# A change to a kernel

A Trainium2 kernel in raw Bass. Each change is traced through the code before it is run; then its result is given, and at the end why.

## The inputs

From the reference program:

~~~python
D_MODEL = 2048
BATCH = 1
SEQ = 512
DEPTH = 2
N_EVEN = (DEPTH + 1) // 2
N_ODD = DEPTH // 2
RWKV_WIDTH = D_MODEL // 2
RWKV_HEAD = 64
RWKV_HEADS = RWKV_WIDTH // RWKV_HEAD
RWKV_LORA = 64
S5_WIDTH = D_MODEL // 2
S5_GROUP = 16
S5_GROUPS = S5_WIDTH // S5_GROUP
S5_STATE = 64
A_IN = 4 * RWKV_WIDTH + 2 * RWKV_LORA
B_IN = 2 * S5_WIDTH
EVEN_IN = A_IN + B_IN
EVEN_MIX = RWKV_WIDTH + S5_WIDTH
MLA_HEADS = 16
QK_NOPE = 128
QK_ROPE = 64
V_HEAD = 128
Q_LORA = 512
KV_LORA = 512
MLA_WIDTH = MLA_HEADS * V_HEAD
ODD_IN = Q_LORA + KV_LORA + QK_ROPE + MLA_WIDTH
ROPE_BASE = 10000.0
Q_BLOCK = 128
NORM_EPS = 1e-6
LNX_EPS = 64e-5
kernel_name = 'hybrid_rwkv7_s5_mla_trunk'
~~~

The reference program's inputs, by name, type and shape:

~~~text
x: float32 [1, 512, 2048]
c: float32 [1, 2048]
positions: int32 [1, 512]
ev_ada_w: float32 [1, 2048, 6144]
ev_ada_b: float32 [1, 6144]
ev_norm_pre: float32 [1, 2048]
ev_norm_post: float32 [1, 2048]
ev_w_in: float32 [1, 2048, 6272]
ev_mu: float32 [1, 4224]
ev_w0: float32 [1, 1024]
ev_w2: float32 [1, 64, 1024]
ev_a0: float32 [1, 1024]
ev_a2: float32 [1, 64, 1024]
ev_k_k: float32 [1, 1024]
ev_k_a: float32 [1, 1024]
ev_r_k: float32 [1, 1024]
ev_lnx_g: float32 [1, 1024]
ev_lnx_b: float32 [1, 1024]
ev_lam_re: float32 [1, 64, 64]
ev_lam_im: float32 [1, 64, 64]
ev_log_dt: float32 [1, 64]
ev_b_re: float32 [1, 64, 64, 16]
ev_b_im: float32 [1, 64, 64, 16]
ev_c_re: float32 [1, 64, 16, 64]
ev_c_im: float32 [1, 64, 16, 64]
ev_d: float32 [1, 1024]
ev_glu_w: float32 [1, 1024, 1024]
ev_glu_b: float32 [1, 1024]
ev_w_out: float32 [1, 2048, 2048]
od_ada_w: float32 [1, 2048, 6144]
od_ada_b: float32 [1, 6144]
od_norm_pre: float32 [1, 2048]
od_norm_post: float32 [1, 2048]
od_w_in: float32 [1, 2048, 3136]
od_q_norm: float32 [1, 512]
od_w_q_up: float32 [1, 512, 3072]
od_kv_norm: float32 [1, 512]
od_w_kv_up: float32 [1, 512, 4096]
od_w_out: float32 [1, 2048, 2048]
~~~

## The kernel

This version passes the check below. Parts that the changes do not touch are left out, as marked.

~~~python
import concourse.bass as bass
from concourse import mybir
from contextlib import ExitStack
import numpy as np
F32 = mybir.dt.float32
F32R = mybir.dt.float32r
ALU = mybir.AluOpType
ACT = mybir.ActivationFunctionType
AX = mybir.AxisListType
P = 128
D = 2048
L = 512
KT = D // P
TT = L // P
W = D // 2
FT = W // P
HN = 64
CH = 64
NC = L // CH
LEVELS = 6
DECAY = float(np.exp(-0.5))
# ... lines 22 to 30 left out
SAFE_TURN = 6.283185
EPS = 1e-6
LNX_EPS = 64e-5
# ... lines 34 to 40 stand in the diff
P_IN1 = P_OUT0 + 16
P_UP = P_IN1 + 1 + 12 * 2
P_OUT1 = P_UP + 16
# ... lines 44 to 51 left out
class Chain:
    def __init__(self, eng, sem):
        self.eng, self.sem, self.base, self.n = eng, sem, 0, 0
# ... lines 55 to 59 left out
    def wait(self):
        self.eng.wait_ge(self.sem, self.base + self.n)
    def enter(self, i, per, first=0):
        self.saved, self.per = self.base + self.n, per
        self.base, self.n = i * per + (self.saved - first * per), 0
    def leave(self, turns):
        assert self.n == self.per, (self.n, self.per)
        self.base, self.n = self.saved + turns * self.per, 0
# ... lines 68 to 138 left out
def trunk(nc, A, out):
    ctx = ExitStack()
    with ctx:
# ... lines 142 to 144 left out
        top = [start]
        def sb(name, shape, dt=F32):
            size = 4
            for n in shape[1:]:
                size *= n
            here = top[0]
            top[0] += (size + 31) // 32 * 32
            assert top[0] <= start + slab_bytes, (name, top[0] - start - slab_bytes)
            return nc.alloc_sbuf_tensor_at(name, shape, dt, offset=here)
        def sem(name):
            return ctx.enter_context(nc.semaphore(name))
# ... lines 156 to 161 left out
        h1_d = dram("h1_d", [L, D])
        u_d = dram("u_d", [L, W])
        raw = [sb(f"raw{s}", [P, PIECE]) for s in range(2)]
        whi = [sb(f"whi{s}", [P, PIECE], F32R) for s in range(2)]
        wlo = [sb(f"wlo{s}", [P, PIECE], F32R) for s in range(2)]
        cols = sb("cols", [P, NCOLS])
        ident = sb("ident", [P, P])
        ones = sb("ones", [P, P])
        csilu = sb("csilu", [P, 16])
        modc = [sb(f"modc{i}", [P, 32]) for i in range(2)]
        small = sb("small", [P, 16])
# ... lines 173 to 179 stand in the diff
        lo_in = sb("lo_in", [P, L])
        shift = sb("shift", [P, 2, L + 1])
        res = [sb(f"res{s}", [P, 2, L]) for s in range(2)]
        ures = [sb(f"ures{s}", [P, TT, 256]) for s in range(2)]
# ... lines 184 to 192 stand in the diff
        blk1 = sb("blk1", [P, P])
        starts = sb("starts", [P, L])
        tri = sb("tri", [P, 3 * CH])
# ... lines 196 to 208 left out
        here = top[0]
# ... lines 210 to 212 left out
        top[0] = here
# ... lines 214 to 217 left out
        top[0] = keep2
# ... lines 219 to 244 left out
        top[0] = keep2
# ... lines 246 to 249 left out
        top[0] = keep2
        x6 = sb("x6", [P, TT, D])
        y6 = sb("y6", [P, TT, D])
        ztmp6 = sb("ztmp6", [P, 2, L])
        assert top[0] <= keep + 80 * 1024
        top[0] = keep2
# ... lines 256 to 260 left out
        here = top[0]
# ... lines 262 to 265 left out
        assert top[0] <= keep + 80 * 1024
        top[0] = here
        probs = [sb(f"probs{a}", [P, TT, L]) for a in range(2)]
        qn, qp, key9 = ([sb(f"{n}{a}", [P, L]) for a in range(2)] for n in ("qn", "qp", "key"))
        v9 = sb("v9", [P, TT, 2 * P])
        assert top[0] <= keep + 80 * 1024
        top[0] = keep + 144 * 1024
# ... lines 273 to 277 left out
        ps = [ctx.enter_context(nc.psum_tensor(f"ps{i}", [P, 512], F32)) for i in range(8)]
        def col(name, i, n=1):
            o = COLS[name][0]
            return cols[:, o + i:o + i + n]
        def rcol(name, i, j=0, step=1, rows=slice(0, P)):
            o, n = COLS[name]
            return cols[rows, o:o + n // step * step].rearrange("p (a b) -> p a b", b=step)[:, i, j:j + 1]
        raw_full = [sem(f"raw_full{s}") for s in range(2)]
# ... lines 286 to 295 stand in the diff
        proj_out = sem("proj_out")
        mixed = sem("mixed")
        res_stored = [sem(f"res_stored{s}") for s in range(2)]
# ... lines 299 to 327 left out
        def load_piece(sp, k, n):
            s = n % 2
            if isinstance(k, int) and k == 0 and n < 2:
                pass
            else:
                sp.wait_ge(hi_ready, k * 2 + (n - 1))
                sp.wait_ge(lo_ready, k * 2 + (n - 1))
            sp.dma_start(raw[s][:, :], A["ws"][k + n // 2, s]).then_inc(raw_full[s], 16)
        def split_hi(act, k, n):
            s = n % 2
            act.wait_ge(raw_full[s], k * 16 + (n // 2 + 1) * 16)
            if not (isinstance(k, int) and k == 0 and n < 2):
                act.wait_ge(piece_used, k * 2 + (n - 1))
            act.activation(whi[s][:, :], raw[s][:, :], ACT.Copy).then_inc(hi_ready, 1)
        def split_lo(pool, k, n):
            s = n % 2
            pool.wait_ge(hi_ready, k * 2 + (n + 1))
            pool.tensor_tensor(wlo[s][:, :], raw[s][:, :], whi[s][:, :].bitcast(F32),
                               ALU.subtract).then_inc(lo_ready, 1)
        def piece_ready(pe, k, n):
            pe.wait_ge(hi_ready, k * 2 + (n + 1))
            pe.wait_ge(lo_ready, k * 2 + (n + 1))
# ... lines 350 to 384 stand in the diff
                sp.wait_ge(u_stored[s], 32)
            for name, buf in (("blk1", blk1), ("starts", starts), ("tri", tri), ("corner", corner)):
                sp.dma_start(buf[...], A[name]).then_inc(mask_in, 16)
            with sp.Fori(0, FT // 2) as k:
                sp.wait_ge(phase_over, k * 3 + 6)
                for u in range(2):
                    sp.dma_start(rkv[u][:, :, :], mixed_d.rearrange("(a b) u p t -> b u p a t", a=4)
                                 [k, u, :, 0:3]).then_inc(pair_in[u], 16)
                    sp.dma_start(lora[u][:, :, :], A["lora"][k, u]).then_inc(pair_in[u], 16)
# ... lines 394 to 396 left out
            for buf, src in ((swap, "swap"), (sign, "sign"), (expo, "expo"), (count, "count"),
                             (lam, "lam"), (bc, "bc")):
                sp.dma_start(buf[...], A[src]).then_inc(s5_in, 16)
            sp.dma_start(d_row[:, :, :].rearrange("p g q -> p (g q)"),
                         A["d"].partition_broadcast(GP)).then_inc(s5_in, 16)
# ... lines 402 to 408 left out
            with sp.Fori(0, FT - 1) as b:
# ... lines 410 to 418 left out
                  .then_inc(sgt_in[n], 16)
            sp.dma_start(mix_tiles[:, 0:FT, :], mix_d[0:4].rearrange("a u p t -> p (a u) t"))\
              .then_inc(mix_in, 16)
# ... lines 422 to 431 stand in the diff
                load_piece(sp, k, P_OUT0 + 2)
                load_piece(sp, k, P_OUT0 + 3)
            sp.wait_ge(h_ready, 1)
            sp.dma_start(h1_d.rearrange("(a p) d -> p a d", p=P), x6[:, :, :]).then_inc(h_stored, 16)
            sp.wait_ge(phase_over, 3 * 9)
            sp.wait_ge(h_stored, 16)
            sp.dma_start(pos[:, :], A["pos"].partition_broadcast(P)).then_inc(rope_in, 16)
            sp.dma_start(rope_c[:, :], A["rope_c"]).then_inc(rope_in, 16)
            sp.dma_start(fold[:, :], A["fold"]).then_inc(rope_in, 16)
            sp.dma_start(neg_tri[:, :], A["neg_tri"]).then_inc(rope_in, 16)
            load_piece(sp, 0, P_IN1 + 2)
            with sp.Fori(0, 12) as k:
                load_piece(sp, k, P_IN1 + 3)
                load_piece(sp, k, P_IN1 + 4)
            with sp.Fori(0, 8) as k:
                load_piece(sp, k, P_UP + 2)
                load_piece(sp, k, P_UP + 3)
            sp.wait_ge(mix_split, 2 * KT)
            sp.dma_start(x6[:, :, :], h1_d.rearrange("(a p) d -> p a d", p=P)).then_inc(h_in, 16)
            with sp.Fori(0, 7) as k:
                load_piece(sp, k, P_OUT1 + 2)
                load_piece(sp, k, P_OUT1 + 3)
            sp.wait_ge(h_ready, 2)
            sp.dma_start(out[0].rearrange("(a p) d -> p a d", p=P), x6[:, :, :]).then_inc(h_stored, 16)
            sp.wait_ge(h_stored, 32)
        @block.gpsimd
        def _(pool):
            pool.memset(ones[:, :], 1.0).then_inc(consts_set, 1)
            with pool.Fori(0, N_PIECES // 2) as k:
                split_lo(pool, k, 0)
                split_lo(pool, k, 1)
# ... lines 463 to 484 stand in the diff
                        act.wait_ge(z_ready, KT * layer + k - 1)
# ... lines 486 to 492 stand in the diff
            act.wait_ge(piece_used, 1)
            act.activation(shift[:, 0, 1:257], ps[7][:, 0:256], ACT.Copy).then_inc(proj_out, 1)
            act.activation(shift[:, 0, 257:], ps[7][:, 256:], ACT.Copy).then_inc(proj_out, 1)
# ... lines 496 to 498 left out
            def copy_group(k, u):
# ... lines 500 to 504 left out
                act.activation(shift[:, 1, 1:], ps[2 * u + 1][:, :], ACT.Copy).then_inc(proj_out, 1)
            def store_group(k, u, silu):
                act.wait_ge(mixed, k * 2 + (u + 2))
                if silu:
                    ch(act.activation(res[u][:, :, :], res[u][:, :, :], ACT.Silu))
                    ch.wait()
                act.dma_start(mixed_d[k * 2 + u].rearrange("j p t -> p j t"),
                              res[u][:, :, :]).then_inc(res_stored[u], 16)
            with act.Fori(0, 6) as k:
                ch.enter(k, 2)
# ... lines 515 to 517 left out
                ch.leave(6)
            with act.Fori(6, 8) as k:
                ch.enter(k, 4, 6)
# ... lines 521 to 524 left out
            def u_group(k, u, first):
# ... lines 526 to 534 left out
                o.then_inc(proj_out, 1)
                ch.wait()
                act.wait_ge(proj_out, k * 2 + (u + 3))
# ... lines 538 to 542 left out
            for k in range(10, 12):
                for u in range(2):
# ... lines 545 to 550 left out
                    act.activation(res[u][:, 1, :], ps[5 + 2 * u][:, :], ACT.Silu).then_inc(proj_out, 1)
                    ch.wait()
                    act.wait_ge(proj_out, k * 2 + (u + 3))
# ... lines 554 to 557 left out
            with act.Fori(0, FT // 2) as k:
# ... lines 559 to 599 left out
                for u in range(2):
                    act.wait_ge(y_centred, k * 2 + (u + 1))
                    act.activation(sq[u][:, :], cum[u][:, :], ACT.Square).then_inc(y_squared, 1)
# ... lines 603 to 659 left out
            for n in range(4):
# ... lines 661 to 664 left out
                ch(act.activation(gsig[u][:, 0, :], ps[2 * u][:, :], ACT.Sigmoid, bias=col("glub", 2 * n)))
                act.activation(gsig[u][:, 1, :], ps[2 * u + 1][:, :], ACT.Sigmoid,
                               bias=col("glub", 2 * n + 1)).then_inc(glu_out, 1)
            def out_group(layer, k, u, last=False):
                first = (P_OUT0, P_OUT1)[layer] + 2 * u + 2
                if not last:
                    for h in range(2):
                        split_hi(act, k * 2, first + h)
                act.wait_ge(piece_used, k * 4 + first)
                for t in range(TT):
# ... lines 675 to 677 left out
                    ch(o) if t < TT - 1 else o.then_inc(out_read, 1)
            def out_stage(layer):
                act.wait_ge(mix_split, KT * (layer + 1))
                act.sem_inc(out_read, 2)
                with act.Fori(0, 3) as k:
                    ch.enter(k, 6)
                    for u in range(2):
                        out_group(layer, k, u)
                    ch.leave(3)
# ... lines 687 to 689 left out
                ch.wait()
                for t in range(TT):
                    ch(act.activation(zl[:, 4 * t:4 * t + 4, :].rearrange("p a b -> p (a b)"),
                                      y6[:, t, :], ACT.Square, accum_out=small[:, t:t + 1]))
                ch.wait()
                act.activation(small[:, 4:8], small[:, 0:4], ACT.Sqrt, bias=EPS,
# ... lines 696 to 702 stand in the diff
            act.wait_ge(rope_sine, 1)
            act.activation(r1[:, :], r1[:, :], ACT.Sin, scale=SAFE_TURN).then_inc(rope_sine, 1)
            for h in range(3):
                split_hi(act, 0, P_IN1 + h)
            act.sem_inc(in1_read, 2)
# ... lines 708 to 713 left out
            with act.Fori(0, 2) as k:
                ch.enter(k, 2)
# ... lines 716 to 718 left out
                ch.leave(2)
            with act.Fori(0, 4) as k:
                ch.enter(k, 2)
# ... lines 722 to 724 left out
                ch.leave(4)
            over(act, 10)
            for i in range(8):
                if i >= 2:
                    act.wait_ge(c_summed, i - 1)
                act.activation((r1, r2)[i % 2][:, :], cq[:, i, :], ACT.Square).then_inc(c_squared, 1)
# ... lines 731 to 735 left out
            act.sem_inc(a_act, aj.total("act"))
            with act.Fori(0, H // 2) as k:
# ... lines 738 to 750 left out
                for a in range(2):
                    for b in range(TT):
                        i, w = TT * a + b, (b + 1) * P
                        act.wait_ge(max_ready, k * 8 + (i + 1))
                        p = job(("s", a, b))
                        act.activation(probs[a][:, b, 0:w], p[:, 0:w], ACT.Exp, scale=SCALE,
                                       bias=stat[:, 0, i:i + 1],
                                       accum_out=stat[:, 1, i:i + 1]).then_inc(a_act, 1)
            over(act, 11)
            out_stage(1)
            over(act, 12)
        @block.tensor
# ... lines 763 to 779 stand in the diff
                    if k >= 2:
                        pe.wait_ge(z_scaled, KT * layer + k - 1)
                    for t in range(TT):
                        last = pe.transpose(ps[2 + k % 2][:, t * P:(t + 1) * P],
                                            xt[:, t, k * P:(k + 1) * P], ident[:, :])
                    last.then_inc(x_turned, 1)
            def half_tile(bank, s, h, j, width, wide):
                for kk in range(wide):
                    k = h * wide + kk
                    o = kk * width + j * P
                    hi, lo = whi[s][:, o:o + P], wlo[s][:, o:o + P]
                    for n, (a, b) in enumerate(((hi, zh), (hi, zl), (lo, zh))):
                        last = pe.matmul(bank, a, b[:, k, :], start=(k == 0 and n == 0),
                                         stop=(k == KT - 1 and n == 2))
                return last
            def group(k, n, b):
                for h in range(2):
                    piece_ready(pe, k, n + h)
                    for j in range(2):
# ... lines 799 to 814 stand in the diff
                    for h in range(2):
                        piece_ready(pe, k * 2, 2 * u + 1 + h)
                        s = (1 + h) % 2
                        for t in range(TT):
                            for kk in range(8):
                                kt = h * 8 + kk
                                hi, lo = (w[s][:, kk * 256:(kk + 1) * 256] for w in (whi, wlo))
                                for n, (a, b) in enumerate(((zh, hi), (zl, hi), (zh, lo))):
                                    last = pe.matmul(ps[4 - 4 * u + t][:, 0:256],
                                                     a[:, kt, t * P:(t + 1) * P], b,
                                                     start=(kt == 0 and n == 0),
                                                     stop=(kt == KT - 1 and n == 2))
                        last.then_inc(piece_used, 1)
            with pe.Fori(10, 12) as k:
                for u in range(2):
# ... lines 830 to 836 stand in the diff
                def has_read(*keys):
                    for who, count in (("dve", r_dve), ("act", r_act)):
                        reads = [rj.reads(x) for x in keys if rj.reader(x) == who]
# ... lines 840 to 1009 left out
            def out_gemm(layer, first_piece):
                with pe.Fori(0, 4) as k:
                    for u in range(2):
                        pe.wait_ge(out_read, k * 2 + (10 * layer + u + 1))
                        for h in range(2):
                            pe.wait_ge(mix_split, KT * layer + FT * (h + 1))
# ... lines 1016 to 1030 left out
            pe.wait_ge(z_ready, 2 * KT)
            over(pe, 9)
            piece_ready(pe, 0, P_IN1)
            half_tile(ps[7][:, :], P_IN1 % 2, 0, 0, P, KT).then_inc(piece_used, 1)
# ... lines 1035 to 1046 left out
            with pe.Fori(0, H // 2) as k:
                def read9(*keys):
                    for who, count in (("dve", a_dve), ("act", a_act)):
                        turn = aj.total(who)
                        reads = [turn + aj.reads(x) for x in keys if aj.reader(x) == who]
                        if reads:
                            pe.wait_ge(count, k * turn + max(reads))
# ... lines 1054 to 1097 left out
                for a in range(2):
                    for b in range(TT):
                        w, q = (b + 1) * P, slice(b * P, (b + 1) * P)
                        p = bank9(("s", a, b), ("qn", a), ("qp", a), ("key", a))
                        first = pe.matmul(p[:, 0:w], qn[a][:, q], key9[a][:, 0:w], start=True, stop=False)
                        if a == 0 and b == 0:
                            first.then_inc(piece_used, 1)
# ... lines 1105 to 1108 left out
                def turn_probs(i):
                    a, b = divmod(i, TT)
# ... lines 1111 to 1116 left out
                def weigh(i):
                    a, b = divmod(i, TT)
# ... lines 1119 to 1124 left out
                    if b == TT - 1:
# ... lines 1126 to 1131 left out
            over(pe, 11)
            out_gemm(1, P_OUT1)
            over(pe, 12)
# ... lines 1135 to 1166 stand in the diff
                ch.wait()
                for t in range(TT):
                    o = dve.tensor_scalar(xt[:, t, :], xt[:, t, :], small[:, 8 + t:9 + t], None,
                                          ALU.mult)
                    if t < TT - 1:
                        ch(o)
                ch.wait()
                o.then_inc(x_normed, 1)
            def split_z(layer, ztmp):
                for k in range(KT):
                    dve.wait_ge(z_scaled, KT * layer + k + 1)
                    ch(dve.tensor_copy(zh[:, k, :], ztmp[:, k % 2, :]))
# ... lines 1179 to 1193 stand in the diff
            ch(dve.memset(acc[:, :, :], 0.0))
            ch.wait()
            def mix(j, out_ap, mu, o_inc=None):
                ch(dve.tensor_tensor(out_ap, shift[:, j, 0:L], shift[:, j, 1:], ALU.subtract))
                ch.wait()
                return dve.scalar_tensor_tensor(out_ap, out_ap, mu, shift[:, j, 1:],
                                                ALU.mult, ALU.add)
            dve.wait_ge(proj_out, 2)
            mix(0, lo_in[:, :], col("mu", 32)).then_inc(mixed, 1)
            def mix_group(k, u, first):
                dve.wait_ge(proj_out, k * 2 + (u + 3))
                if not first:
# ... lines 1206 to 1224 stand in the diff
                    dve.memset(b[u][:, :, :], 0.0).then_inc(state_zero, 1)
                ch(dve.memset(ra[u][:, :, :], 0.0))
                ch(dve.memset(grow[u][:, :, 0:1], 1.0))
            ch.wait()
            dve.wait_ge(state_zero, 6)
            dve.wait_ge(mask_in, 64)
            def rwkv_turn(k):
# ... lines 1232 to 1237 left out
                for u in range(2):
                    b = read(("norm", u))
                    ch(dve.tensor_scalar(root[u][:, :], b[:, :], 1e-24, None, ALU.max))
                    ch.wait()
                    dve.sem_inc(norm_max, 1)
                    dve.sem_inc(r_dve, 1)
                for u in range(2):
                    dve.wait_ge(r_act, k * rj.total("act") + rj.reads(("decay", u)))
                    ch(dve.tensor_scalar(cum[u][:, :], cum[u][:, :], -DECAY, None, ALU.mult))
                    ch.wait()
                    dve.tensor_tensor_scan(cum[u][:, :], starts[:, :], cum[u][:, :], 0.0,
                                           ALU.mult, ALU.add).then_inc(cum_done, 1)
                for u in range(2):
# ... lines 1251 to 1256 left out
                    ch.wait()
# ... lines 1258 to 1261 left out
                    ch.wait()
# ... lines 1263 to 1265 left out
                    ch.wait()
                    dve.sem_inc(bonus_in, 1)
                for u in range(2):
# ... lines 1269 to 1271 left out
                    for h in range(2):
                        rows, blk = slice(64 * h, 64 * h + 64), slice(64 * h, 64 * h + 64)
# ... lines 1274 to 1280 left out
                    ch.wait()
                    dve.sem_inc(operands, 1)
# ... lines 1283 to 1323 left out
                for u in range(2):
# ... lines 1325 to 1327 left out
                    ch.wait()
                    dve.sem_inc(r_dve, 1)
                    dve.sem_inc(y_centred, 1)
                for u in range(2):
# ... lines 1332 to 1334 left out
                    ch.wait()
                    ch(dve.tensor_tensor(y, y, root[u][:, :], ALU.mult))
                    ch.wait()
                    ch(dve.tensor_scalar(y, y, rcol("lnxg", k, u, 2), rcol("lnxb", k, u, 2),
                                         ALU.mult, ALU.add))
                    ch.wait()
                    ch(dve.tensor_tensor(y, y, bonus[u][:, :], ALU.add))
                    ch.wait()
# ... lines 1343 to 1348 left out
            def do(ins):
                ch(ins)
                ch.wait()
# ... lines 1352 to 1383 left out
            dve.sem_inc(s5_angle, 1)
# ... lines 1385 to 1411 left out
            def s5_turn(b):
# ... lines 1413 to 1422 left out
                dve.sem_inc(s5_angle, 1)
# ... lines 1424 to 1427 left out
                def outer(o, first, powers_n, one, two):
# ... lines 1429 to 1436 left out
                    ch.wait()
# ... lines 1438 to 1449 left out
                ch.wait()
# ... lines 1451 to 1453 left out
                dve.sem_inc(kpad_ready, 1)
# ... lines 1455 to 1461 left out
                flat = lambda ap: ap.rearrange("p g c -> p (g c)")
                dve.wait_ge(s_act, b * sj.total("act") + sj.reads("v"))
                ch(dve.tensor_tensor(flat(t5a[:, :, :]), p[:, :], flat(sinc[:, :, :]), ALU.mult))
                ch.wait()
                dve.sem_inc(s_dve, 1)
# ... lines 1467 to 1470 left out
                dve.sem_inc(x_ready, 1)
# ... lines 1472 to 1474 left out
                ch.wait()
                dve.sem_inc(s_dve, 1)
# ... lines 1477 to 1479 left out
                dve.sem_inc(x_ready, 1)
# ... lines 1481 to 1486 left out
            def split_tiles(first, n, tile, done):
                for i in range(n):
                    ch(dve.tensor_copy(zh[:, first + i, :], tile(i)))
                    ch.wait()
                    dve.tensor_tensor(zl[:, first + i, :], tile(i), zh[:, first + i, :].bitcast(F32),
                                      ALU.subtract).then_inc(done, 1)
# ... lines 1493 to 1504 left out
            dve.wait_ge(piece_used, P_GLU + 4)
            split_tiles(FT, FT, lambda i: mix_tiles[:, FT + i, :], mix_split)
            def add_residual(layer):
                dve.wait_ge(root_done, 2 * layer + 2)
                ch(dve.reciprocal(small[:, 8:12], small[:, 4:8]))
                ch.wait()
# ... lines 1511 to 1516 left out
                ch.wait()
                dve.sem_inc(h_ready, 1)
# ... lines 1519 to 1528 left out
            dve.sem_inc(angle, 1)
# ... lines 1530 to 1549 left out
            dve.sem_inc(a_dve, aj.total("dve"))
            dve.sem_inc(o_read, 2)
            def attention_turn(k):
# ... lines 1553 to 1558 left out
                for i in range(10):
                    if i < 8:
# ... lines 1561 to 1565 left out
                        dve.sem_inc(max_ready, 1)
# ... lines 1567 to 1590 left out
            split_tiles(0, KT, lambda i: sg1[:, i, :], mix_split)
            add_residual(1)
            over(dve, 12)
def arrange(i):
    f = lambda n: np.ascontiguousarray(i[n])
    def groups(w, rows, width):
        n = w.shape[1] // width
        w = w.reshape(rows // P, P, n, width).transpose(2, 1, 0, 3)
        return w.reshape(-1, P, rows // P * width)
    def halves(g):
        n = g.shape[0]
        return g.reshape(n, P, 2, PIECE).transpose(0, 2, 1, 3).reshape(2 * n, P, PIECE)
    w0 = f("ev_w_in")[0]
    a_in = 4 * W + 128
    pieces = [groups(w0[:, 4 * W:a_in], D, P),
              halves(groups(np.concatenate([w0[:, :4 * W], w0[:, a_in:]], 1), D, 256)),
              groups(f("ev_glu_w")[0], W, 256),
              halves(groups(f("ev_w_out")[0], D, 256))]
    w1 = f("od_w_in")[0]
    pe = w1[:, 1024:1088]
    pe_both = np.concatenate([pe, pe[:, 32:], pe[:, :32]], 1)
    pieces += [groups(pe_both, D, P),
               halves(groups(np.concatenate([w1[:, :1024], w1[:, 1088:]], 1), D, 256))]
    q = f("od_w_q_up")[0].reshape(512, 16, 192)
    q = np.concatenate([q, q[:, :, 160:192], q[:, :, 128:160]], 2)
    kv = f("od_w_kv_up")[0].reshape(512, 16, 256)
    for hp in range(8):
        pieces.append(groups(q[:, 2 * hp:2 * hp + 2].reshape(512, 512), 512, 512))
        k2 = kv[:, 2 * hp:2 * hp + 2, :128].reshape(512, 256)
        v2 = kv[:, 2 * hp:2 * hp + 2, 128:].reshape(512, 256)
        pieces.append(groups(np.concatenate([k2, v2], 1), 512, 512))
# ... lines 1622 to 1628 stand in the diff
           "lnxg": f("ev_lnx_g")[0], "lnxb": f("ev_lnx_b")[0], "glub": f("ev_glu_b")[0],
           "pre1": f("od_norm_pre")[0], "ab1": f("od_ada_b")[0, :2 * D],
           "qn": f("od_q_norm")[0], "kvn": f("od_kv_norm")[0]}
    cols = np.concatenate([vec[n].reshape(k, P).T for n, k in VECTORS], 1)
    return {
        **lora_and_masks(f), **s5_layout(f),
        "ws": ws.reshape(N_PIECES // 2, 2, P, PIECE), "ada": np.ascontiguousarray(ada.transpose(0, 1, 3, 2, 4)),
        "cols": np.ascontiguousarray(cols), "ident": np.eye(P, dtype=np.float32),
        "rows": np.stack([f("ev_ada_b")[0, 2 * D:], f("ev_norm_post")[0],
                          f("od_ada_b")[0, 2 * D:], f("od_norm_post")[0]]),
        "x": f("x")[0], **rotary_layout(), "pos": f("positions")[0],
    }
def rotary_layout():
    i = np.arange(P)
    freq = np.float32(1) / np.float32(10000) ** ((2 * (i % 32)).astype(np.float32) / np.float32(64))
    sign = np.where(i < 64, 0, np.where(i < 96, -1, 1))
    return {"rope_c": np.stack([freq, sign], 1).astype(np.float32),
            "fold": (i[:, None] % 64 == i[None] % 64).astype(np.float32),
            "neg_tri": np.where(i[None] > i[:, None], -1e30, 0).astype(np.float32)}
def lora_and_masks(f):
    w2, a2 = (f(n)[0].reshape(64, FT // 2, 2, P).transpose(1, 2, 0, 3) for n in ("ev_w2", "ev_a2"))
    zero = np.zeros_like(w2)
    lora = np.stack([np.concatenate([w2, zero], 2), np.concatenate([zero, a2], 2)], 3)
    i = np.arange(P)
    head, t = i // CH, i % CH
    tri = np.concatenate([t[:, None] <= np.arange(CH)[None],
                          (head[:, None] == head[None]) & (t[:, None] < t[None])], 1)
    corner = np.stack([(i[:, None] // (2 * m) == i[None] // (2 * m)) & (i[:, None] // m % 2 == 1)
                       & (i[None] // m % 2 == 0) for m in (2 ** n for n in range(LEVELS))], 1)
    return {"lora": lora, "tri": tri.astype(np.float32), "corner": corner.astype(np.float32),
            "blk1": (head[:, None] == head[None]).astype(np.float32),
            "starts": np.tile((np.arange(L) % CH != 0).astype(np.float32), (P, 1))}
def s5_layout(f):
# ... lines 1662 to 1670 left out
    return {"lam": np.ascontiguousarray(lam), "bc": np.ascontiguousarray(bc), "swap": swap,
            "sign": np.stack([half, -half], 1), "expo": np.tile(expo, (P, 1)),
            "count": np.tile(np.arange(C8, dtype=np.float32), (P, 1)), "d": f("ev_d")[0]}
# ... lines 1674 to 1687 left out
~~~

## The check

Each version is built for the chip and then run in the instruction-level simulator with its race detector on. The run must end, and the outputs must be finite and agree with the reference within bounds. A version can fail by a data race, a semaphore race, a deadlock, NaN or inf, wrong values, a read of memory that it has not written, or a refusal by the build. The simulator fills memory that was never written with NaN and refuses most reads of bytes that still belong to an earlier tile. The race detector takes semaphore waits and drains, with what follows from them, as order. Queue order serves between TensorE's matmuls and transposes, except in the row-tile case below; on another engine it does not order a compute instruction's write after an earlier compute instruction's read, whatever the distance. It also counts as data races, when nothing orders them, two engines on one PSUM bank and 32-partition quadrant, reads included; two matmuls from different row tiles of one tiling mode into one bank and quadrant; and two Pool instructions in which different Q7 cores both read or both write the same 16 partitions, the cores being counted from each operand's start partition. A wait on an engine's compute instruction covers its earlier compute instructions. Most reads of SBUF or PSUM bytes last written under another tensor's name are refused, padding included.

## Change 1, to the kernel above

~~~diff
--- before.py
+++ after.py
@@ -34,7 +34,7 @@
 H = 16
 SCALE = 192 ** -0.5
 PIECE = 2048
-QUARTER = 3 * D // 4
+A_SLOTS = 8
 P_IN0 = 0
 P_GLU = P_IN0 + 1 + 24 * 2
 P_OUT0 = P_GLU + 4
@@ -173,7 +173,6 @@
         gp = [sb("gp0", [P, D]), None]
         keep = top[0]
         xt = sb("xt", [P, TT, D])
-        post_b = sb("post_b", [P, D])
         top1 = top[0]
         top[0] = keep
         gp[1] = sb("gp1", [P, D])
@@ -184,9 +183,15 @@
         assert top[0] <= top1
         keep2 = keep + (D + L) * 4
         top[0] = top1
+        post_b = sb("post_b", [P, D])
+        acc = sb("acc", [P, 3, D])
+        here = top[0]
         ztmp = sb("ztmp", [P, 2, L])
-        acc = sb("acc", [P, 4, QUARTER])
-        ada = [sb(f"ada{s}", [P, QUARTER]) for s in range(2)]
+        top[0] = here
+        ada2 = [sb(f"ada2_{s}", [P, D]) for s in range(2)]
+        here = top[0]
+        ada1 = [sb(f"ada1_{s}", [P, D]) for s in range(A_SLOTS)]
+        top[0] = here
         zh = sb("zh", [P, KT, L], F32R)
         zl = sb("zl", [P, KT, L], F32R)
         top[0] = keep2
@@ -286,10 +291,12 @@
         hi_ready, lo_ready, piece_used = sem("hi_ready"), sem("lo_ready"), sem("piece_used")
         phase_over = sem("phase_over")
         dve_chain, act_chain = sem("dve_chain"), sem("act_chain")
-        cols_in, ident_in, x_in, gb_in = sem("cols_in"), sem("ident_in"), sem("x_in"), sem("gb_in")
+        cols_in, ident_in, x_in, gb_in, gp1_in = (sem(n) for n in (
+            "cols_in", "ident_in", "x_in", "gb_in", "gp1_in"))
         consts_set, csilu_set = sem("consts_set"), sem("csilu_set")
-        ada_full = [sem(f"ada_full{s}") for s in range(2)]
-        ada_used = sem("ada_used")
+        ada1_full = [sem(f"ada1_full{s}") for s in range(A_SLOTS)]
+        ada2_full = [sem(f"ada2_full{s}") for s in range(2)]
+        ada1_used, ada2_used = sem("ada1_used"), sem("ada2_used")
         acc_ready, mod_sums, mod_ready = sem("acc_ready"), sem("mod_sums"), sem("mod_ready")
         x_normed, x_turned, z_scaled = sem("x_normed"), sem("x_turned"), sem("z_scaled")
         z_ready, root_done = sem("z_ready"), sem("root_done")
@@ -350,35 +357,54 @@
         def over(eng, n):
             eng.drain().then_inc(phase_over, 1)
             eng.wait_ge(phase_over, 3 * n)
-        def load_ada(sp, layer, k, q):
-            s = q % 2
-            if not (isinstance(k, int) and k == 0 and q < 2 and layer == 0):
-                sp.wait_ge(ada_used, k * 4 + (64 * layer + q - 1))
-            sp.dma_start(ada[s][:, :], A["ada"][layer, k, q]).then_inc(ada_full[s], 16)
+        def ada1_piece(k, n):
+            return A["ada"][0].rearrange("(a b) t p f -> a b t p f", b=4)[k, n // 2, n % 2]
+        def ada2_first(k, u):
+            return (k * 8 + 4 * u) if isinstance(k, int) and k < 2 else k * 6 + (4 + 3 * u)
+        def ada2_piece(k, u, q):
+            if isinstance(k, int) and k < 2:
+                return A["ada"][0, 8 * k + 4 * u + q, 2]
+            return A["ada"].rearrange("l (a b) t p f -> (l a) b t p f", b=2)[k + (KT // 2 - 2), u, q]
         @block.sync
         def _(sp):
             sp.dma_start(cols[:, :], A["cols"]).then_inc(cols_in, 16)
             sp.dma_start(ident[:, :], A["ident"]).then_inc(ident_in, 16)
-            for q in range(4):
-                load_ada(sp, 0, 0, q)
+            for n in range(2):
+                sp.dma_start(ada1[n][:, :], ada1_piece(0, n)).then_inc(ada1_full[n], 16)
             sp.dma_start(xt[:, :, :], A["x"].rearrange("(a p) d -> p a d", p=P)).then_inc(x_in, 16)
-            with sp.Fori(1, KT) as k:
-                for q in range(4):
-                    load_ada(sp, 0, k, q)
+            for n in range(2, A_SLOTS):
+                sp.dma_start(ada1[n][:, :], ada1_piece(0, n)).then_inc(ada1_full[n], 16)
+            with sp.Fori(1, 2 * KT // A_SLOTS) as k:
+                for n in range(A_SLOTS):
+                    sp.wait_ge(ada1_used, k * A_SLOTS + (n + 1 - A_SLOTS))
+                    sp.dma_start(ada1[n][:, :], ada1_piece(k, n)).then_inc(ada1_full[n], 16)
             load_piece(sp, 0, 0)
             load_piece(sp, 0, 1)
+            sp.dma_start(gp[0][:, :], A["rows"][0].partition_broadcast(P)).then_inc(gb_in, 16)
+            sp.dma_start(post_b[:, :], A["rows"][1].partition_broadcast(P)).then_inc(gb_in, 16)
             load_piece(sp, 0, 2)
             sp.wait_ge(phase_over, 3)
+            sp.dma_start(gp[1][:, :], A["rows"][2].partition_broadcast(P)).then_inc(gp1_in, 16)
+            def group_pieces(k, adas):
+                for u in range(2):
+                    load_piece(sp, k * 2, 2 * u + 3)
+                    load_piece(sp, k * 2, 2 * u + 4)
+                    for q in range(adas):
+                        m = ada2_first(k, u)
+                        s = (4 * u + q if adas == 4 else 3 * u + q) % 2
+                        if not (isinstance(k, int) and k == 0 and u == 0 and q < 2):
+                            sp.wait_ge(ada2_used, m + (q - 1))
+                        sp.dma_start(ada2[s][:, :], ada2_piece(k, u, q)).then_inc(ada2_full[s], 16)
+            for k in range(2):
+                group_pieces(k, 4)
+            with sp.Fori(2, 10) as k:
+                group_pieces(k, 3)
+            sp.wait_ge(mod_ready, 2)
             sp.dma_start(post_b[:, :], A["rows"][3].partition_broadcast(P)).then_inc(gb_in, 16)
-            sp.dma_start(gp[1][:, :], A["rows"][2].partition_broadcast(P)).then_inc(gb_in, 16)
-            with sp.Fori(0, KT) as g:
-                load_piece(sp, g, 3)
-                load_piece(sp, g, 4)
-                for q in range(4):
-                    load_ada(sp, 1, g, q)
-            with sp.Fori(KT, (P_GLU - 1) // 2) as g:
-                load_piece(sp, g, 3)
-                load_piece(sp, g, 4)
+            group_pieces(10, 0)
+            load_piece(sp, 11 * 2, 3)
+            load_piece(sp, 11 * 2, 4)
+            load_piece(sp, 11 * 2, 5)
             sp.wait_ge(phase_over, 6)
             for s in range(2):
                 sp.wait_ge(res_stored[s], 16 * 10)
@@ -422,10 +448,10 @@
             load_piece(sp, 0, P_GLU + 2)
             load_piece(sp, 0, P_GLU + 3)
             for n in range(2, 4):
+                load_piece(sp, 0, P_GLU + 2 + n)
                 sp.wait_ge(glu_mixed, n - 1)
                 sp.dma_start(sgt[n % 2][:, :, :], sgate_d[n].rearrange("j p t -> p j t"))\
                   .then_inc(sgt_in[n % 2], 16)
-                load_piece(sp, 0, P_GLU + 2 + n)
             sp.wait_ge(glu_mixed, 4)
             sp.dma_start(x6[:, :, :], A["x"].rearrange("(a p) d -> p a d", p=P)).then_inc(h_in, 16)
             with sp.Fori(0, 8) as k:
@@ -463,22 +489,19 @@
         @block.scalar
         def _(act):
             ch = Chain(act, act_chain)
-            act.dma_start(post_b[:, :], A["rows"][1].partition_broadcast(P)).then_inc(gb_in, 16)
-            act.dma_start(gp[0][:, :], A["rows"][0].partition_broadcast(P)).then_inc(gb_in, 16)
             act.wait_ge(cols_in, 16)
             act.activation(csilu[:, :], col("c", 0, 16), ACT.Silu).then_inc(csilu_set, 1)
-            def norm_stage(layer, xt, ztmp):
+            def norm_stage(layer, xt, ztmp, squares):
                 if layer == 0:
                     act.wait_ge(x_in, 16)
                 else:
                     act.wait_ge(h_ready, 1)
                 for t in range(TT):
-                    ch(act.activation(zl[:, 4 * t:4 * t + 4, :].rearrange("p a b -> p (a b)"), xt[:, t, :],
-                                      ACT.Square, accum_out=small[:, t:t + 1]))
+                    ch(act.activation(squares[t], xt[:, t, :], ACT.Square, accum_out=small[:, t:t + 1]))
                 ch.wait()
                 act.activation(small[:, 4:8], small[:, 0:4], ACT.Sqrt, bias=EPS,
                                scale=1.0 / D).then_inc(root_done, 1)
-                act.wait_ge(mod_ready, layer + 1)
+                act.wait_ge(mod_ready, 2 * layer + 1)
                 for k in range(KT):
                     act.wait_ge(x_turned, KT * layer + k + 1)
                     if k >= 2:
@@ -486,7 +509,7 @@
                     act.activation(ztmp[:, k % 2, :], ps[2 + k % 2][:, :], ACT.Identity,
                                    bias=modc[layer][:, k:k + 1],
                                    scale=modc[layer][:, 16 + k:17 + k]).then_inc(z_scaled, 1)
-            norm_stage(0, xt, ztmp)
+            norm_stage(0, xt, ztmp, [w[:, :] for w in (*whi, *wlo)])
             split_hi(act, 0, 0)
             over(act, 1)
             split_hi(act, 0, 1)
@@ -696,7 +719,8 @@
                                scale=1.0 / D).then_inc(root_done, 1)
             out_stage(0)
             over(act, 8)
-            norm_stage(1, x6, ztmp6)
+            norm_stage(1, x6, ztmp6, [zl[:, 4 * t:4 * t + 4, :].rearrange("p a b -> p (a b)")
+                                      for t in range(TT)])
             over(act, 9)
             act.wait_ge(angle, 1)
             act.activation(r2[:, :], r1[:, :], ACT.Sin, scale=SAFE_TURN / 2).then_inc(rope_sine, 1)
@@ -763,17 +787,17 @@
         def _(pe):
             pe.wait_ge(ident_in, 16)
             pe.wait_ge(consts_set, 1)
-            def mod_sums_of(layer):
-                pe.wait_ge(acc_ready, layer + 1)
+            def column_sums():
                 flat = acc[:, :, :].rearrange("p a b -> p (a b)")
                 for j in range(32):
                     last = pe.matmul(ps[0][:, j:j + 1], flat[:, j * P:(j + 1) * P], ones[:, 0:1],
                                      start=True, stop=True)
+                return last
+            def gate_sums():
                 for j in range(4):
-                    last = pe.matmul(ps[4 + j][:, :], ones[:, :],
-                                     flat[:, 2 * D + 512 * j:2 * D + 512 * (j + 1)],
+                    last = pe.matmul(ps[4 + j][:, :], ones[:, :], acc[:, 2, 512 * j:512 * (j + 1)],
                                      start=True, stop=True)
-                last.then_inc(mod_sums, 1)
+                return last
             def turn_x(layer, xt):
                 pe.wait_ge(x_normed, layer + 1)
                 for k in range(KT):
@@ -799,16 +823,22 @@
                         last = half_tile(ps[b + j][:, :], (n + h) % 2, h, j, 256, 8)
                     last.then_inc(piece_used, 1)
                 return last
-            mod_sums_of(0)
+            pe.wait_ge(acc_ready, 1)
+            column_sums().then_inc(mod_sums, 1)
             turn_x(0, xt)
             pe.wait_ge(z_ready, KT)
             over(pe, 1)
             piece_ready(pe, 0, 0)
             half_tile(ps[7][:, :], 0, 0, 0, P, KT).then_inc(piece_used, 1)
-            with pe.Fori(0, 8) as k:
-                for u in range(2):
-                    pe.wait_ge(proj_out, k * 2 + (u + 1))
-                    group(k * 2, 2 * u + 1, 2 * u)
+            for first, end in ((0, 2), (2, 8)):
+                with pe.Fori(first, end) as k:
+                    for u in range(2):
+                        pe.wait_ge(proj_out, k * 2 + (u + 1))
+                        group(k * 2, 2 * u + 1, 2 * u)
+                if first == 0:
+                    pe.wait_ge(acc_ready, 2)
+                    gate_sums().then_inc(mod_sums, 1)
+            pe.wait_ge(mod_ready, 2)
             with pe.Fori(8, 10) as k:
                 for u in range(2):
                     pe.wait_ge(proj_out, k * 2 + (u + 1))
@@ -830,7 +860,9 @@
                     pe.wait_ge(proj_out, k * 2 + (u + 1))
                     group(k * 2, 2 * u + 1, 4 + 2 * u)
             pe.wait_ge(proj_out, 2 + 24)
-            mod_sums_of(1)
+            pe.wait_ge(acc_ready, 3)
+            column_sums()
+            gate_sums().then_inc(mod_sums, 1)
             over(pe, 2)
             pe.wait_ge(mask_in, 64)
             with pe.Fori(0, FT // 2) as k:
@@ -1135,32 +1167,49 @@
         @block.vector
         def _(dve):
             ch = Chain(dve, dve_chain)
-            ch(dve.memset(acc[:, :, :], 0.0))
+            ch(dve.memset(acc[:, 0:2, :], 0.0))
             dve.wait_ge(csilu_set, 1)
             ch.wait()
-            def add_ada(layer, k, q):
-                dve.wait_ge(ada_full[q % 2], k * 32 + (512 * layer + 16 * (q // 2) + 16))
-                dve.scalar_tensor_tensor(acc[:, q, :], ada[q % 2][:, :], csilu[:, k:k + 1] if
-                                         isinstance(k, int) else
-                                         csilu[:, :].rearrange("p (a b) -> p a b", b=1)[:, k, :],
-                                         acc[:, q, :], ALU.mult, ALU.add).then_inc(ada_used, 1)
-            def mod_finish(layer):
-                if layer == 1:
-                    dve.wait_ge(gb_in, 64)
-                else:
-                    dve.wait_ge(gb_in, 32)
-                dve.wait_ge(mod_sums, layer + 1)
+            def add_ada(part, piece, c, done):
+                dve.scalar_tensor_tensor(acc[:, part, :], piece[:, :], c, acc[:, part, :],
+                                         ALU.mult, ALU.add).then_inc(done, 1)
+            def add_ada1(k):
+                for n in range(A_SLOTS):
+                    dve.wait_ge(ada1_full[n], k * 16 + 16)
+                    if isinstance(k, int):
+                        c = csilu[:, 4 * k + n // 2:4 * k + n // 2 + 1]
+                    else:
+                        c = csilu[:, :].rearrange("p (a b) -> p a b", b=4)[:, k, n // 2:n // 2 + 1]
+                    add_ada(n % 2, ada1[n], c, ada1_used)
+            def add_ada2(k, u, adas):
+                for q in range(adas):
+                    if adas == 4:
+                        m = 8 * k + 4 * u + q
+                        dve.wait_ge(ada2_full[m % 2], 16 * (m // 2 + 1))
+                        if m:
+                            dve.wait_ge(ada2_used, m)
+                        add_ada(2, ada2[m % 2], csilu[:, m:m + 1], ada2_used)
+                    else:
+                        dve.wait_ge(ada2_full[(3 * u + q) % 2], k * 48 + 16 * (3 + (3 * u + q) // 2))
+                        add_ada(q, ada2[(3 * u + q) % 2], csilu[:, :].rearrange(
+                            "p (a b) -> p a b", b=2)[:, k - 2, u:u + 1], ada2_used)
+            def finish_columns(layer):
                 m = modc[layer]
                 ch(dve.tensor_tensor(m[:, :], ps[0][:, 0:32], col(f"ab{layer}", 0, 32), ALU.add))
+                ch.wait()
+                ch(dve.scalar_tensor_tensor(m[:, 16:32], m[:, 16:32], 1.0, col(f"pre{layer}", 0, 16),
+                                            ALU.add, ALU.mult))
+                ch.wait()
+            def finish_gate(layer):
+                dve.wait_ge(gb_in, 16 * (2 + layer))
+                if layer == 1:
+                    dve.wait_ge(gp1_in, 16)
                 for j in range(4):
                     ch(dve.tensor_tensor(gp[layer][:, j * 512:(j + 1) * 512], ps[4 + j][:, :],
                                          gp[layer][:, j * 512:(j + 1) * 512], ALU.add))
                 ch.wait()
-                ch(dve.scalar_tensor_tensor(m[:, 16:32], m[:, 16:32], 1.0, col(f"pre{layer}", 0, 16),
-                                            ALU.add, ALU.mult))
                 ch(dve.tensor_tensor(gp[layer][:, :], gp[layer][:, :], post_b[:, :], ALU.mult))
                 ch.wait()
-                dve.sem_inc(mod_ready, 1)
             def norm_x(layer, xt):
                 dve.wait_ge(root_done, 2 * layer + 1)
                 ch(dve.reciprocal(small[:, 8:12], small[:, 4:8]))
@@ -1179,15 +1228,15 @@
                     ch.wait()
                     dve.tensor_tensor(zl[:, k, :], ztmp[:, k % 2, :], zh[:, k, :].bitcast(F32),
                                       ALU.subtract).then_inc(z_ready, 1)
-            for q in range(4):
-                add_ada(0, 0, q)
+            add_ada1(0)
             norm_x(0, xt)
-            with dve.Fori(1, KT) as k:
-                for q in range(4):
-                    add_ada(0, k, q)
-            dve.wait_ge(ada_used, 4 * KT)
+            with dve.Fori(1, 2 * KT // A_SLOTS) as k:
+                add_ada1(k)
+            dve.wait_ge(ada1_used, 2 * KT)
             dve.sem_inc(acc_ready, 1)
-            mod_finish(0)
+            dve.wait_ge(mod_sums, 1)
+            finish_columns(0)
+            dve.sem_inc(mod_ready, 1)
             split_z(0, ztmp)
             over(dve, 1)
             ch(dve.memset(shift[:, :, 0:1], 0.0))
@@ -1206,19 +1255,33 @@
                     dve.wait_ge(res_stored[u], k * 16)
                 ch(mix(0, res[u][:, 0, :], rcol("mu", k, 2 * u, 4)))
                 mix(1, res[u][:, 1, :], rcol("mu", k, 2 * u + 1, 4)).then_inc(mixed, 1)
-            def turn(k, first):
-                ch.enter(k, 6, 0 if first else 1)
-                for u in range(2):
-                    for q in range(4):
-                        add_ada(1, k * 2 + u, q)
-                    mix_group(k, u, first)
-                ch.leave(1 if first else 7)
-            turn(0, True)
-            with dve.Fori(1, 8) as k:
-                turn(k, False)
-            dve.wait_ge(ada_used, 8 * KT)
+            for k in range(2):
+                for u in range(2):
+                    add_ada2(k, u, 4)
+                    if k == 1 and u == 1:
+                        dve.wait_ge(ada2_used, KT)
+                        dve.sem_inc(acc_ready, 1)
+                    mix_group(k, u, k == 0)
+            dve.wait_ge(mod_sums, 2)
+            finish_gate(0)
+            dve.sem_inc(mod_ready, 1)
+            ch(dve.memset(acc[:, :, :], 0.0))
+            ch.wait()
+            with dve.Fori(2, 8) as k:
+                ch.enter(k, 6, 2)
+                for u in range(2):
+                    add_ada2(k, u, 3)
+                    mix_group(k, u, False)
+                ch.leave(6)
+            with dve.Fori(8, 10) as k:
+                for u in range(2):
+                    add_ada2(k, u, 3)
+            dve.wait_ge(ada2_used, 4 * KT)
             dve.sem_inc(acc_ready, 1)
-            mod_finish(1)
+            dve.wait_ge(mod_sums, 3)
+            finish_columns(1)
+            finish_gate(1)
+            dve.sem_inc(mod_ready, 1)
             over(dve, 2)
             for u in range(2):
                 for b in (b_d, k_d, v_d):
@@ -1622,7 +1685,7 @@
     pieces.append(halves(groups(f("od_w_out")[0], D, 256)))
     ws = np.concatenate(pieces, 0)
     assert ws.shape == (N_PIECES, P, PIECE), ws.shape
-    ada = np.stack([f("ev_ada_w")[0], f("od_ada_w")[0]]).reshape(2, KT, P, 4, QUARTER)
+    ada = np.stack([f("ev_ada_w")[0], f("od_ada_w")[0]]).reshape(2, KT, P, 3, D)
     vec = {"c": f("c")[0], "mu": f("ev_mu")[0], "pre0": f("ev_norm_pre")[0],
            "ab0": f("ev_ada_b")[0, :2 * D], "w0": f("ev_w0")[0], "a0": f("ev_a0")[0],
            "kk": f("ev_k_k")[0], "ka": f("ev_k_a")[0], "rk": f("ev_r_k")[0],
~~~

### Trace

1. Hunks in order.
- Constants: QUARTER goes and A_SLOTS = 8 comes.
- Layout: post_b moves past top1. acc becomes [P,3,D]. ada2 (2 slots) overlays ztmp, and ada1 (8 slots) overlays zh/zl.
- Semaphores: gp1_in, ada1_full[8], ada2_full[2], ada1_used, ada2_used.
- SP queue: ada loads rewritten, gp[0]/post_b loads moved to SP, and the weight prefetch of the in-projection regrouped as `group_pieces`.
- SP, GLU part: `load_piece(sp, 0, P_GLU + 2 + n)` moves before the glu_mixed wait.
- Scalar: squares go to whi/wlo for layer 0; mod_ready target is 2*layer+1.
- Tensor: sums split into column_sums (ps[0]) and gate_sums (ps[4..7]), with gate 0 after k = 0..1.
- Vector: ada1 for layer 0 columns, ada2 for layer 0 gate and layer 1; finish split in two.
- Host: ada reshaped to (2, KT, P, 3, D).

2. Space. Old tail after xt: 8 (post_b) + 4 + 24 + 12 + 64 = 112 KiB. New: 8 + 24 + 16 + 64 = 112 KiB, and ada1 is 8 × 8 = 64 KiB, exactly zh plus zl. The `assert top[0] <= top1` region is now only xt's 32768 bytes: gp1 8192 + lo_in 2048 + shift 4104 padded to 4128 + res 8192 + ures 8192 = 30752. It fits. post_b lands at keep+32 KiB, as before.

3. Do overlays collide? zh is first written in split_z, after `dve.wait_ge(ada1_used, 2 * KT)`, where 2*KT = 32, the total: 4 turns of 8. The layer 0 squares no longer use zl, which would have hit ada1; whi/wlo are four [P, 2048] tiles and `split_hi(act, 0, 0)` follows ch.wait. Pool's wlo write waits on hi_ready, incremented by a later ACT instruction. ada2 overwrites ztmp only after `sp.wait_ge(phase_over, 3)`. These close.

4. ada2 counts. Layer 0: m = 8k+4u+q, slot m%2. Layer 1: M = 6k+4+3u+q, first M = 16 at k = 2, last 54+4+3+2 = 63 at k = 9. SP waits ada2_used ≥ M-1, so piece M-2 is consumed. DVE waits 48k+16(3+(3u+q)//2): at k = 2, u = 0, q = 0 that is 144 = 16·9, the ninth load of slot 0, which matches M = 16. At the end 16·32 = 512 for M = 63. Total 64 = 4·KT. Index k+6 at k = 2 gives 8, the first layer 1 pair. Sound.

5. Order of accumulation. For ada2 layer 0, `dve.wait_ge(ada2_used, m)` orders each add. For layer 1 the parts repeat at distance 3 and the load of M waits on add M-2, so the full wait orders it. For ada1, part n%2 repeats at distance 2. In turn 0 eight loads have no wait, and add_ada1 waits only `ada1_full[n]`. So is add 2 on acc[:,0,:] ordered after add 0? No semaphore orders it; one Vector instruction stands between. The Trainium skill's VectorE page says one intervening DVE op removed the stale read it measured, which is a measurement about stale data and not a stated order. The check does not take queue order for a write after an earlier read. A data race here is therefore possible.

6. PSUM. gate_sums(0) writes ps[4..7] after k = 1; ps[7] from the first half_tile was copied by ACT, covered by the proj_out waits (≥ 4 by k = 1, u = 1). DVE reads ps[4..7] before mod_ready 2, and `pe.wait_ge(mod_ready, 2)` precedes k = 8, whose banks are 0..7. The layer 1 sums follow `pe.wait_ge(proj_out, 2 + 24)`. mod_ready reaches 1, 2, 3 and ACT wants 1 and 3. The acc memset follows mod_sums 2. Nothing here fails.

7. gb_in: two loads give 32, the third 48; finish_gate waits 32 and 48. post_b is reloaded after mod_ready 2, when gate 0 has read it. Closed.

8. Weight pieces. load_piece(k, n) loads piece 2k+n, as its waits `k * 2 + (n - 1)` show. P_GLU = 0+1+48 = 49. Old: pieces 0, 1, 2, then g = 0..23 gives 2g+3 and 2g+4, so 3..50. Then `P_GLU + 2` = 51, 52, 53, 54, 55 and so on, an unbroken sequence.

9. New sequence: 0, 1, 2. group_pieces(k) passes k*2, so pieces 4k+2u+3 and 4k+2u+4: k = 0 gives 3..6, k = 9 gives 39..42, k = 10 gives 43..46. Then `load_piece(sp, 11 * 2, 3)`, 4 and 5 give 47, 48, 49. The queue next meets phase_over 6, and the next printed load is 51. Is piece 50 loaded elsewhere? The unprinted SP lines are not in the diff, and a load of 50 in them would have doubled it in the passing kernel, where the old loop already loaded it at g = 23, n = 4. In the GLU hunk the moved line loads 53 and 54 as before. So piece 50 has no load.

10. Consequence. Slot 0 has received pieces 0, 2, ..., 48: 25 loads, raw_full[0] = 400. Splitting piece 50 waits `k * 16 + (n // 2 + 1) * 16` = 26·16 = 416. The next load into slot 0 is piece 52, and SP first waits hi_ready ≥ 51. Only pieces 0..49 can be split before 50, so hi_ready stops at 50. SP waits for ACT and ACT waits for SP. Pool stands too: its loop over all N_PIECES//2 pairs waits hi_ready 51 for piece 50. Load 51 itself passes with hi_ready ≥ 50 but raises raw_full[1] only. The cycle does not depend on timing.

11. Weighing. The missing load of piece 50 stops the kernel on every schedule, at the GLU weights. The ada1 adds at distance 2 come earlier in time but are a fault only if the detector refuses that spacing for in-place adds. The certain fault ranks first: the forecast is a hang, with a data race as the alternative.

Verdict before the run: it deadlocks (chance of passing: 4 in 100).

### Result

The version failed with a data race.

~~~text
RaceCondition: Single-core race (core 0)
READ(acc_72) without proper synchronization with prior op WRITE(acc_72) which is DVE instruction #2, but this READ is only synchronized with DVE instructions through #1.
Prior Instruction I-6328 : DVE TensorScalarPtr wait:S[ada1_full0]>=16 out=[dt.float32@acc_72_set:[[6144, 128], [1, 2048]]] in=[dt.float32@ada1_0_76_set:[[2048, 128], [1, 2048]], dt.float32@csilu_58_set:[[16, 128], [1, 1]], dt.float32@acc_72_set:[[6144, 128], [1, 2048]]] op0=AluOpType.mult reverse0=False op1=AluOpType.add reverse1=False apply_transpose=False is_tensor_scalar_addr=False is_scalar_tensor_tensor=True is_tensor_tensor_scan=False negate_second_output=False  update:S[ada1_used]++1
Current Instruction I-6332 : DVE TensorScalarPtr wait:S[ada1_full2]>=16 out=[dt.float32@acc_72_set:[[6144, 128], [1, 2048]]] in=[dt.float32@ada1_2_78_set:[[2048, 128], [1, 2048]], dt.float32@csilu_58_set+1:[[16, 128], [1, 1]], dt.float32@acc_72_set:[[6144, 128], [1, 2048]]] op0=AluOpType.mult reverse0=False op1=AluOpType.add reverse1=False apply_transpose=False is_tensor_scalar_addr=False is_scalar_tensor_tensor=True is_tensor_tensor_scan=False negate_second_output=False  update:S[ada1_used]++1
~~~

## Trying a fix

Step 5 found it: I-6332, add 2 on `acc[:, 0, :]`, reads what I-6328, add 0 and DVE instruction #2, wrote; its order reaches only #1. The repair tried here waits on `ada1_used`. Step 9's unloaded piece 50 needs its own line.

~~~diff
--- before.py
+++ after.py
@@ -406,4 +406,5 @@
             load_piece(sp, 11 * 2, 4)
             load_piece(sp, 11 * 2, 5)
+            load_piece(sp, 11 * 2, 6)
             sp.wait_ge(phase_over, 6)
             for s in range(2):
@@ -1177,4 +1178,6 @@
                 for n in range(A_SLOTS):
                     dve.wait_ge(ada1_full[n], k * 16 + 16)
+                    if not (isinstance(k, int) and k == 0 and n == 0):
+                        dve.wait_ge(ada1_used, k * A_SLOTS + n)
                     if isinstance(k, int):
                         c = csilu[:, 4 * k + n // 2:4 * k + n // 2 + 1]
~~~

Add 8k+n now waits for all 8k+n earlier increments, so every read of `acc` follows its last write; the count is reachable because only earlier adds are counted. The new load is piece 2·22+6 = 50, the twenty-sixth on slot 0, giving `raw_full[0]` its 416. It waits for piece 48's split, as in the passing kernel. Layer 1 adds are ordered through their loads. A fault resting on left-out lines remains possible, but looks unlikely. Chance of passing: 85 in 100.

The patched version passed the check.

The run confirms the two hunks together: the race is gone and the check ends. The hang over piece 50 was never run, so that hunk is not proven alone, and the patched version was not run on a chip. The wait cures the fault but adds more order than needed: a count of 8k + n - 1 would cover the same part. Nor was a wait on `ada1_used` the only possible repair: a drain, or a wait on another semaphore that covers the earlier add, also counts as order.

## Why change 1 failed

The check's rule decides: semaphore waits and drains count as order, and Vector queue order does not order this read after the write. Before the change, a load waited until the add two before it was done, while a part recurred four adds later.

For a chip, the Trainium skill's VectorE page measured one intervening DVE op removing stale reads; harm is unlikely, but not excluded.

The trace in hindsight. Step 5 named the reported pair, but called the race only "possible", and step 11 put it below the hang because it was "a fault only if the detector refuses that spacing". The check as printed settles that, and no printed line supplies a wait or a drain between add 0 and add 2. The race was therefore certain, and it comes long before the GLU weights.

Step 5 also spoke only of turn 0. In later turns the load of piece m waits for `ada1_used` of at least m-7, while add m-2 completes at m-1, so they were exposed as well, apart from the first two adds of turn 1, which the waits in `norm_x` order after turn 0 (not run). Step 5's clearing of the `ada2` adds is right: for layer 1 the load of M stands behind add M-2, and a part recurs three adds later. The patched version passed without a further wait there.

Steps 9 and 10 hold on recount. That hang was not run, because the race came first and the patched version loads piece 50.

To carry over. When a change deepens a load buffer in front of in-place accumulation on VectorE, recompute which earlier add the load's wait still covers and compare it with the distance at which the accumulator recurs. If the recurrence is shorter and no other semaphore wait or drain covers it, this check reports a race, even with another Vector instruction between.
